# A change to a kernel

A Trainium2 kernel in Tile. Each change is traced through the code before it is run; then its result is given, and at the end why.

## The inputs

From the reference program:

~~~python
D_MODEL = 1024
BATCH = 1
SEQ = 512
DEPTH = 1
EPS = 1e-6
GLA_HEADS = 4
GLA_HDK = 48
GLA_HDV = 96
GLA_DK = GLA_HEADS * GLA_HDK
GLA_DV = GLA_HEADS * GLA_HDV
GLA_LR = 16
GLA_TAU = 16.0
GLA_CHUNK = 64
SB_HEADS = 6
SB_HD = 64
SB_W = SB_HEADS * SB_HD
SB_BLOCK = 128
POOL_WINDOWS = (2, 4, 8, 16)
POOL_GROUPS = 4
POOL_GC = 64
POOL_W = POOL_GROUPS * POOL_GC
POOL_MAX = 16
D_MIX = GLA_DV + SB_W + POOL_W
PROJ_SIZES = (GLA_DK, GLA_DK, GLA_DV, GLA_DV, GLA_LR, SB_W, SB_W, SB_W, POOL_W)
D_PROJ = GLA_DK * 2 + GLA_DV * 2 + GLA_LR + SB_W * 3 + POOL_W
MOE_GROUPS = 4
MOE_EPG = 8
N_EXPERTS = MOE_GROUPS * MOE_EPG
MOE_TOPK = 2
D_EXPERT = 256
PLE_DIM = 256
kernel_name = "hybrid_gla_stickbreak_pool_hmoe"
_drawn_inputs = setup_inputs
def setup_inputs(seed: int = 0) -> dict:
    key = jax.random.key(seed)
    ks = jax.random.split(key, 24)
    L, D = DEPTH, D_MODEL
    nrm = lambda k, shape, s: jax.random.normal(k, shape, jnp.float32) * s
    gain = lambda k, shape: 1.0 + 0.02 * jax.random.normal(k, shape, jnp.float32)
    return {
        "x": nrm(ks[0], (BATCH, SEQ, D), 1.0),
        "p": nrm(ks[1], (DEPTH, BATCH, SEQ, PLE_DIM), 1.0),
        "norm1_g": gain(ks[2], (L, D)),
        "w_in": nrm(ks[3], (L, D, D_PROJ), D ** -0.5),
        "gla_w_lr2": nrm(ks[4], (L, GLA_LR, GLA_DK), GLA_LR ** -0.5),
        "gla_b_lr": nrm(ks[5], (L, GLA_DK), 0.1),
        "gla_norm_g": gain(ks[6], (L, GLA_HDV)),
        "pool_w": nrm(ks[7], (L, POOL_GROUPS, POOL_GC, POOL_GC), POOL_GC ** -0.5),
        "pool_scale": gain(ks[8], (L, POOL_W)),
        "w_out": nrm(ks[9], (L, D_MIX, D), D_MIX ** -0.5),
        "norm2_g": gain(ks[10], (L, D)),
        "router_group_w": nrm(ks[11], (L, D, MOE_GROUPS), D ** -0.5),
        "router_group_b": nrm(ks[12], (L, MOE_GROUPS), 0.01),
        "router_exp_w": nrm(ks[13], (L, D, N_EXPERTS), D ** -0.5),
        "router_exp_b": nrm(ks[14], (L, N_EXPERTS), 0.01),
        "exp_w_gate": nrm(ks[15], (L, N_EXPERTS, D, D_EXPERT), D ** -0.5),
        "exp_w_up": nrm(ks[16], (L, N_EXPERTS, D, D_EXPERT), D ** -0.5),
        "exp_w_down": nrm(ks[17], (L, N_EXPERTS, D_EXPERT, D), D_EXPERT ** -0.5),
        "ple_norm_g": gain(ks[18], (L, D)),
        "ple_gate_w": nrm(ks[19], (L, D, D), D ** -0.5),
        "ple_gate_b": nrm(ks[20], (L, D), 0.01),
        "ple_proj_w": nrm(ks[21], (L, PLE_DIM, D), PLE_DIM ** -0.5),
        "final_norm_g": gain(ks[22], (D,)),
    }
def setup_inputs(seed=0):
    import zlib
    import numpy as np
    out = dict(_drawn_inputs(seed))
    spreads = {}
    factors = {'gla_norm_g': 14.157,
     'pool_scale': 11.63,
     'router_group_b': 8.0,
     'router_exp_b': 18.707,
     'ple_norm_g': 64.0,
     'ple_gate_b': 64.0,
     'final_norm_g': 8.01,
     'norm2_g': 4.388}
    for name, (base, spread) in spreads.items():
        noise = np.random.default_rng([zlib.crc32(name.encode()), seed]).standard_normal(out[name].shape)
        drawn = base * np.exp(spread * noise) if base else spread * noise
        out[name] = __import__('jax').numpy.asarray(drawn.astype(out[name].dtype))
    for name, factor in factors.items():
        out[name] = (out[name] * factor).astype(out[name].dtype)
    return out
~~~

## The kernel

This version passes the check below. Parts that the changes do not touch are left out, as marked.

~~~python
from contextlib import ExitStack, nullcontext
import concourse.bass as bass
import concourse.tile as tile
from concourse import mybir
from concourse._compat import with_exitstack
F32 = mybir.dt.float32
F32R = mybir.dt.float32r
BF = mybir.dt.bfloat16
I32 = mybir.dt.int32
U32 = mybir.dt.uint32
U8 = mybir.dt.uint8
AF = mybir.ActivationFunctionType
ALU = mybir.AluOpType
PSUM = bass.MemoryType.PSUM
P = 128
S = 512
D = 1024
NT = S // P
KC = D // P
EPS = 1e-6
NWP = 5
WO_EARLY = (4, 5, 6, 7)
WO_LATE = (3, 0, 1, 2)
ON_POOL = (0, 3, 7)
W_IN = (384, 400, 384, 384, 256, 384, 384)
FILL = (8, 3, 0, 1, 0, 1, 0, 1, 0, 1, 1, 1, 4, 2, 2, 2, 9)
# ... lines 27 to 32 stand in the diff
class Banks:
    USES = {"pj": (0, 1, 2), "z": (3, 4, 5, 6), "po": (7,),
            "pe": (0, 1, 2), "gu": (0, 1), "dn": (2, 3), "sc": (4, 5), "s4": (4, 5, 2, 3), "pg": (0, 1, 2, 3),
            "xt": (6,), "ht": (7,)}
    def __init__(self, pool):
        self.pool, self.n = pool, {}
    def __call__(self, name, use):
        i = self.n[use] = self.n.get(use, -1) + 1
        banks = self.USES[use]
        return self.pool.tile([P, 512], F32, name=name, tag=f"b{banks[i % len(banks)]}")
def rsqrt_cols(nc, pool, ms, n, tag, K):
    r = pool.tile([P, n], F32, name=tag, tag=tag, bufs=2)
    nc.gpsimd.tensor_tensor(r, ms, K["mhalf"][:, :n], ALU.pow)
    return r
def split(nc, h, l, src):
    nc.scalar.activation(h, src, AF.Copy)
    nc.vector.tensor_tensor(l, src, h.bitcast(F32), ALU.subtract)
def out_proj(nc, K, mixh, mixl, hf, t, ks):
    p = K["ps"]("po", "pj")
    n = 0
    ts_, hs = slice(t * P, (t + 1) * P), slice(hf * 512, hf * 512 + 512)
    for i, k in enumerate(ks):
        for a, b in ((mixh, 0), (mixh, 1), (mixl, 0)):
            nc.tensor.matmul(p, a[k][:, ts_], K["wo"][k][:, b, hs], start=(n == 0), stop=(n == 3 * len(ks) - 1))
            n += 1
        if i < len(ks) - 1:
            yield
    y = K["h1"][t][:, hs]
    nc.vector.tensor_tensor(y, y, p, ALU.add)
    yield
def mixers(ctx, tc, A, K, dbg):
    nc = tc.nc
    V, SC, PE, G = nc.vector, nc.scalar, nc.tensor, nc.gpsimd
    ident, mix, ps = K["ident"], K["mix"], K["ps"]
    sv = mix.tile([P, NT, 512], F32, name="sv", tag="m0")[:, :, :384]
    chunk = {}
    for i, js in ((3, (2, 3)), (1, (4, 5)), (2, (6, 7))):
        m = mix.tile([P, len(js), 2, S], F32R, name="mx", tag=f"m{i}")
        for n, j in enumerate(js):
# ... lines 72 to 75 left out
    pp = pctx.enter_context(tc.tile_pool(name="proj", bufs=1, side="left"))
    gectx = ExitStack()
    ge = gectx.enter_context(tc.tile_pool(name="ge", bufs=1, side="right"))
    gqT = ge.tile([P, 2, S], F32, name="gqT")
    gkT = ge.tile([P, 2, S], F32, name="gkT")
# ... lines 81 to 93 left out
    sb = sbctx.enter_context(tc.tile_pool(name="sb", bufs=1, side="right"))
    half = lambda name: sb.tile([P, 16 + S], F32, name=name, tag="half", bufs=4)
    sqk = {}
    skl = K["eu"].tile([P, 3, S], F32R, name="skl", tag="u7")
# ... lines 98 to 101 left out
    def pj():
        return ps("pj", "pj")
    def pz():
        return ps("z", "z")
    xh = [pp.tile([P, S], F32R, name=f"xh{i}") for i in range(KC)]
    xl = [pp.tile([P, S], F32R, name=f"xl{i}") for i in range(KC)]
# ... lines 108 to 117 stand in the diff
                split(nc, w[:, 0], w[:, 1], raw)
                wp.append(w)
    def piece(j, k):
        load_w(4 * j + k // 2 + NWP)
        w = wp[4 * j + k // 2]
        return w[:, 0, k % 2], w[:, 1, k % 2]
    xr = []
    for k in range(KC):
        tag, n = ("half", 4) if k < 7 else ("a", 2)
        xr.append(e_tile() if k < 3 else sb.tile([P, S], F32, name="xr", tag=tag, bufs=n))
        ld = nc.sync.dma_start(xr[k], A["xT"][k])
        if k % 2 == 0:
            load_w(k // 2 + 1)
        SC.activation(xh[k], xr[k], AF.Copy, scale=g1[:, k:k + 1])
        V.scalar_tensor_tensor(xl[k], xr[k], g1[:, k:k + 1], xh[k].bitcast(F32), ALU.mult, ALU.subtract)
    for k in range(KC):
        SC.activation(xr[k], xr[k], AF.Square)
        if k > 1:
            (G if k % 2 else V).tensor_tensor(xr[k % 2], xr[k % 2], xr[k], ALU.add)
    V.tensor_tensor(xr[0], xr[0], xr[1], ALU.add)
    with tc.issue_after(ld.ins):
        nc.sync.dma_start(ident, A["ident"])
        tri = sb.tile([P, 1280], F32, name="tri", tag="tl", bufs=2)[:, :256]
        nc.sync.dma_start(tri, A["triangles"])
        nc.sync.dma_start(mask, A["mask"])
        nc.sync.dma_start(wlr2, A["w_lr2"])
        nc.sync.dma_start(wpool, A["pool_w"])
        nc.sync.dma_start(pcol, A["pool_cols"])
        nc.sync.dma_start(pcorr, A["pool_corr"])
        nc.sync.dma_start(gng, bcast(A["gla_g"]))
    onec = pp.tile([P, 1], F32, name="onec")
    V.memset(onec, 1.0)
    ms = pp.tile([P, NT], F32, name="ms")
# ... lines 151 to 158 stand in the diff
    def rms_cols():
        pm = ps("pm", "po")
        for t in range(NT):
            PE.matmul(pm[:, t:t + 1], xr[0][:, t * P:(t + 1) * P], onec, start=True, stop=True)
        V.tensor_scalar(ms, pm[:, :NT], 1.0 / D, EPS, ALU.mult, ALU.add)
        G.tensor_tensor(rs, ms, K["mhalf"][:, :NT], ALU.pow)
    def rms_row():
        pr = ps("pr", "po")
        for t in range(NT):
            PE.transpose(pr[:, t * P:(t + 1) * P], rs[:, t:t + 1].to_broadcast([P, P]), ident)
        SC.activation(R, pr, AF.Copy)
    def proj_T(j, blocks, at={}):
        p = [pj() for _ in blocks]
        n = 0
        for k in range(KC):
            at.get(k, int)()
            wh, wl = piece(j, k)
            for a, b in ((wh, xh), (wh, xl), (wl, xh)):
                for (i, _, _), q in zip(blocks, p):
                    PE.matmul(q, a[:, i * P:(i + 1) * P], b[k], start=(n == 0), stop=(n == 3 * KC - 1))
                n += 1
        def rest():
            for (_, out, scale), q in zip(blocks, p):
                if isinstance(out, list):
                    for i, o in enumerate(out):
                        V.tensor_tensor(o, q[64 * i:64 * i + 64], R[64 * i:64 * i + 64], ALU.mult)
                elif scale is None:
                    V.tensor_tensor(out, q, R, ALU.mult)
                else:
                    V.scalar_tensor_tensor(out, q, scale, R, ALU.mult, ALU.mult)
        return rest
    def proj_tok(j, out, at={}, lr=None):
        p = [pz() if j == 1 else pj() for _ in range(3)] + [ps("po", "po") if j == 6 else pz()]
        n = 0
        for k in range(KC):
            at.get(k, int)()
            wh, wl = piece(j, k)
            for a, b in ((xh, wh), (xh, wl), (xl, wh)):
                for t in range(NT):
                    PE.matmul(p[t][:, :W_IN[j]], a[k][:, t * P:(t + 1) * P], b, start=(n == 0), stop=(n == 3 * KC - 1))
                n += 1
        for t in range(NT):
            SC.activation(out[:, t, :], p[t][:, :384], AF.Copy, scale=rs[:, t:t + 1])
            if lr is not None:
                SC.activation(lr[:, t, :16], p[t][:, 384:400], AF.Copy, scale=rs[:, t:t + 1])
    off = {2: 0, 3: 256, 1: 384, 0: 768}
    def sb_head(h, out):
        c, i0 = h // 2, h % 2
        own = slice(64 * i0, 64 * i0 + 64)
        q, kk, kl = sqk[c][:, i0], sqk[c][:, 2 + i0], skl[own, c]
        th = sb.tile([P, 1280], F32R, name="th", tag="th", bufs=2)
        tl = sb.tile([P, 1280], F32R, name="tl", tag="tl", bufs=2)
        a = out[i0] = sb.tile([P, 1280], F32, name="a", tag="a", bufs=2)
# ... lines 212 to 215 left out
        for blocks in ((2, 3), (1,), (0,)):
            z = ps("z", "z")
# ... lines 218 to 270 left out
    def pool_mix(c, u):
# ... lines 272 to 274 left out
        for i, d in enumerate(steps):
            nxt = w[i % 2]
            lo = 64 if i == len(steps) - 1 else 0
# ... lines 278 to 287 left out
        SC.activation(y, p, AF.Copy, scale=pcol[:, 2 + c:3 + c])
# ... lines 289 to 291 left out
        SC.activation(tmp, tmp, AF.Exp, scale=-1.0)
        SC.activation(tmp, tmp, AF.Ln, bias=1.0)
# ... lines 294 to 306 left out
    def qk(j, *which, at={}):
        src = [half("sq")[:, :S] for _ in which]
        out = proj_T(j, [(i, x, 0.125 if kind == "q" else None) for x, (i, kind, c) in zip(src, which)], at)
        def rest():
            out()
            for x, (i, kind, c) in zip(src, which):
                if c not in sqk:
                    sqk[c] = K["eu"].tile([P, 4, S], F32R, name="sqk", tag=f"u{4 + c}")
                for e in range(2):
                    own, other = slice(64 * e, 64 * e + 64), slice(64 - 64 * e, 128 - 64 * e)
                    if kind == "q":
                        q = sqk[c][:, e]
                        SC.activation(q[own], x[own], AF.Copy)
                        V.tensor_tensor(q[other], x[own], q[own].bitcast(F32), ALU.subtract)
                    else:
                        k = sqk[c][:, 2 + e]
                        SC.activation(k[own], x[own], AF.Copy)
                        SC.activation(k[other], x[own], AF.Copy)
                        V.tensor_tensor(skl[own, c], x[own], k[own].bitcast(F32), ALU.subtract)
        return rest
    with tc.manual_schedule(engines={mybir.EngineType.PE}):
        warm(9)
        rest = qk(0, (0, "q", 0), (1, "k", 0), (2, "q", 1), at={7: rms_cols})
# ... lines 330 to 361 left out
        for hf in range(2):
# ... lines 363 to 368 left out
    hp = ctx.enter_context(tc.tile_pool(name="hp", bufs=1, side="left"))
    h1 = K["h1"] = [hp.tile([P, D], F32, name=f"h1_{t}") for t in range(NT)]
# ... lines 371 to 374 left out
        for _ in range(n):
# ... lines 376 to 395 left out
    pe.enter_context(tc.manual_schedule(engines={mybir.EngineType.PE}))
# ... lines 397 to 434 left out
    for n in range(7):
# ... lines 436 to 441 left out
        for c in range(2):
            if n == 0:
                V.tensor_copy(ST[:, c, 0], p[:, c, :96])
            else:
                V.scalar_tensor_tensor(ST[:, c, n], ST[:, c, n - 1], E1[:, c, n * 64 + 63:n * 64 + 64], p[:, c, :96],
                                       ALU.mult, ALU.add)
        fill(FILL[2 + n])
    def heads(t):
        p = pz()
        for h in range(4):
            for par in range(2):
                r = slice(64 * par, 64 * par + 64)
                PE.matmul(p[r, 96 * h:96 * h + 96], att[h][r, t], gv[r, t, 96 * h:96 * h + 96],
                          start=(h == 0), stop=False, skip_group_check=True)
        for h in range(4):
            for par in range(2):
                n, c, i = 2 * t + par, h // 2, h % 2
                if n == 0:
                    continue
                PE.matmul(p[64 * par:64 * par + 64, 96 * h:96 * h + 96], gq2[i][:, c, n * 64:n * 64 + 64], ST[:, c, n - 1],
                          start=False, stop=False, skip_group_check=True)
        SC.activation(o[:, t, :], p[:, :384], AF.Copy)
        for h in range(4):
            SC.activation(spf[:, (h % 2) * 96:(h % 2) * 96 + 96], p[:, 96 * h:96 * h + 96], AF.Square, accum_out=oms[:, t, h:h + 1])
        V.tensor_scalar(oms[:, t], oms[:, t], 1.0 / 96, EPS, ALU.mult, ALU.add)
        ors = rsqrt_cols(nc, gl, oms[:, t], 4, "ors", K)
        V.tensor_tensor(hv(o[:, t]), hv(o[:, t]), ors[:, :, None].to_broadcast([P, 4, 96]), ALU.mult)
        V.tensor_tensor(o[:, t], gs[:, t], o[:, t], ALU.mult)
    def finish(t):
        p = ps("pt", "z")
        for c in range(3):
            PE.transpose(p[:, c * P:(c + 1) * P], o[:, t, c * P:(c + 1) * P], ident)
        pv = p[:, :384].rearrange("p (c n) -> p c n", c=3)
        ts_ = slice(t * P, (t + 1) * P)
        SC.activation(m[:, :, 0, ts_], pv[:, :2], AF.Copy)
        SC.activation(mixh[2][:, ts_], pv[:, 2], AF.Copy)
        V.tensor_tensor(m[:, :, 1, ts_], pv[:, :2], m[:, :, 0, ts_].bitcast(F32), ALU.subtract)
        V.tensor_tensor(mixl[2][:, ts_], pv[:, 2], mixh[2][:, ts_].bitcast(F32), ALU.subtract)
# ... lines 480 to 482 left out
    m = mix.tile([P, 2, 2, S], F32R, name="mx", tag="m0")
    for j in range(2):
        mixh[j], mixl[j] = m[:, j, 0], m[:, j, 1]
    for t in range(NT):
        finish(t)
        fill(FILL[13 + t])
    pe.close()
    if dbg:
        for i in range(8):
            dbg(f"mixh{i}", mixh[i].bitcast(F32))
            dbg(f"mixl{i}", mixl[i].bitcast(F32))
# ... lines 494 to 496 left out
def body(tc, A, out, dbg=None, stage=9):
    nc = tc.nc
    G = nc.gpsimd
    with ExitStack() as ctx:
        K = {}
        per = ctx.enter_context(tc.tile_pool(name="per", bufs=1, side="left"))
        K["mix"] = ctx.enter_context(tc.tile_pool(name="mix", bufs=1, side="right"))
        K["ident"] = per.tile([P, P], F32, name="ident")
        K["mhalf"] = per.tile([P, 16], F32, name="mhalf")
        G.memset(K["mhalf"], -0.5)
# ... lines 507 to 512 stand in the diff
def ffn(ctx, tc, A, K, mixh, mixl, out, dbg, stage):
    nc = tc.nc
# ... lines 515 to 521 stand in the diff
    ur = ctx.enter_context(tc.tile_pool(name="ur", bufs=1, side="right"))
    h1 = K["h1"]
    ring = [(ul, f"u{i}") for i in range(3, NL)] + [(K["eu"], f"u{k}") for k in WO_EARLY]
    ring += [(ul, "u2")] + [(ur, f"u{i}") for i in range(NR)]
    raw_slots = ring[NL - 4], (ul, "u2")
    wo_slots = [(ul, "u0"), (ul, "u1"), (mix, "m1"), (mix, "m2")]
    ring += wo_slots[:2]
    slot_of = {}
    def unit(dt, shape, slot=None):
        slot = slot or ring.pop(0)
        u = slot[0].tile(shape, dt, name="unit", tag=slot[1])
        slot_of[id(u)] = slot, u
        return u
    def free(*us):
        ring.extend(slot_of[id(u)][0] for u in us)
    def big(n, dt=F32, shape=(P, D)):
        return mw.tile(list(shape), dt, name="big", tag=f"big{n}")
    def xt_half(hf, dt=F32):
        return mw.tile([P, 4, P], dt, name="xT", tag=f"xT{hf}")
    order = ExitStack()
    order.enter_context(tc.manual_schedule(engines={mybir.EngineType.SP}))
    g2c = cw.tile([P, KC], F32, name="g2c")
    rw = cw.tile([P, KC, 36], F32, name="rw", tag="rw")
    rb = mw.tile([P, 36], F32, name="rb")
    cm = cw.tile([P, 3, P], BF, name="cm")
    io = cw.tile([P, 104], F32, name="io")
# ... lines 548 to 554 stand in the diff
        raws = [unit(F32, [P, 2, D], slot) for slot in raw_slots]
        for i, k in enumerate(WO_LATE):
            raw = raws[i // 2][:, i % 2]
            nc.sync.dma_start(raw, A["w_out"][k])
            wo[k] = unit(F32R, [P, 2, D], wo_slots[i])
            SC.activation(wo[k][:, 0], raw, AF.Copy)
            (V if i >= 2 else G).tensor_tensor(wo[k][:, 1], raw, wo[k][:, 0].bitcast(F32), ALU.subtract)
    def part(hf, t, ks):
        for _ in out_proj(nc, K, mixh, mixl, hf, t, ks):
            pass
    slab, loads = {}, []
    def load_units(m=96):
        while ring and m and len(slab) < 96:
            n, m = len(slab), m - 1
            n = n - n % 6 + (0, 3, 1, 4, 2, 5)[n % 6]
            slab[n] = unit(F32, [P, 2048])
            loads.append(nc.sync.dma_start(slab[n], A["w_exp"][n // 3, n % 3]).ins)
# ... lines 572 to 576 left out
    nc.sync.dma_start(g2c, A["norm2_c"])
    nc.sync.dma_start(rw, A["router_w"])
    nc.sync.dma_start(cmf, A["count_m"])
    nc.sync.dma_start(io, A["iotas"])
    nc.sync.dma_start(g3c, A["ple_norm_c"])
    load_units(3)
    nc.sync.dma_start(rb, bcast(A["router_b"]))
    load_units(2)
    pT = big(0)
    nc.sync.dma_start(pT, A["pT"])
    pW = unit(F32, [P, 2, D])
    nc.sync.dma_start(pW, A["ple_proj_w"])
    eo = [mix.tile([P, 2, D], F32, name="eo", tag=m) for m in ("m2", "m1")]
    def ple_steps():
        for j in range(8):
            t, hf = j // 2, j % 2
            p = ps("pe", "pe")
            for k in range(2):
                PE.matmul(p, pT[:, k * S + t * P:k * S + (t + 1) * P], pW[:, k, hf * 512:hf * 512 + 512], start=(k == 0), stop=(k == 1))
                if k:
                    e = SC.activation(eo[t // 2][:, t % 2, hf * 512:hf * 512 + 512], p, AF.Copy)
                yield e if k else None
    ple_left = ple_steps()
    def ple(n):
        return [next(ple_left) for _ in range(n)][-1]
    V.tensor_copy(cm.rearrange("p a b -> p (a b)"), cmf)
# ... lines 603 to 609 stand in the diff
    gp = mw.tile([P, NT, 8], F32, name="gp")
    V.memset(gp, -3.0e38)
    def small(name, n, dt=F32, bufs=2):
        return mw.tile([P, n], dt, name=name, tag=name, bufs=bufs)
    def zt(name):
        return ps(name, "z")
    rt_in = {}
    xg = []
    def route_in(t, hf):
        if hf == 0:
            rt_in[t] = small("ms2", 2), {}, ps("pl", "po")
        ms2, hT, pl = rt_in[t]
        hs = slice(hf * 512, hf * 512 + 512)
        p = zt("xt")
        for k in range(4):
            PE.transpose(p[:, k * P:(k + 1) * P], h1[t][:, (4 * hf + k) * P:(4 * hf + k + 1) * P], ident)
        hT[hf] = xt_half(hf)
        SC.activation(hT[hf].rearrange("p k n -> p (k n)"), p, AF.Copy)
        junk = mw.tile([P, 512], BF, name="junk", tag="hidT")
        SC.activation(junk, h1[t][:, hs], AF.Square, accum_out=ms2[:, hf:hf + 1])
    def logits(t, hf):
        ms2, hT, pl = rt_in[t]
        for k in range(4 * hf, 4 * hf + 4):
            PE.matmul(pl[:, :36], hT[hf][:, k % 4], rw[:, k], start=(k == 0), stop=(k == KC - 1))
    def route(t):
        (ms2, hT, pl), ms = rt_in[t], small("ms", 1)
        V.tensor_tensor(ms, ms2[:, 0:1], ms2[:, 1:2], ALU.add)
        V.tensor_scalar(ms, ms, 1.0 / D, EPS, ALU.mult, ALU.add)
        r = rsqrt_cols(nc, mw, ms, 1, "rs2", K)
        tn = xg[1] if t == NT - 1 else big(1)
        SC.activation(tn, h1[t], AF.Copy, scale=r)
        nc.sync.dma_start(tnd[t * P:(t + 1) * P, :], tn)
        yield
        lg = small("lg", 32)
        V.scalar_tensor_tensor(gp[:, t, :4], pl[:, :4], r, rb[:, :4], ALU.mult, ALU.add)
        V.scalar_tensor_tensor(lg, pl[:, 4:36], r, rb[:, 4:], ALU.mult, ALU.add)
        yield
        g8, gi = small("g8", 8, bufs=3), small("gi", 8, U32)
# ... lines 648 to 651 left out
        gf, oh = small("gf", 1), small("oh4", 4)
        V.tensor_copy(gf, gi[:, 0:1])
        yield
        V.tensor_scalar(oh, iota32[:, :4], gf, None, ALU.is_equal)
        V.tensor_scalar(gf, gf, 8.0, None, ALU.mult)
        yield
        pr, ein = small("pr", 32), small("ein", 8)
        V.tensor_tensor(pr.rearrange("p (g e) -> p g e", g=4), lg.rearrange("p (g e) -> p g e", g=4),
                        oh[:, :, None].to_broadcast([P, 4, 8]), ALU.mult)
        yield
        V.tensor_reduce(ein, pr.rearrange("p (g e) -> p e g", g=4), AX, ALU.add)
        yield
        e8, ei = small("e8", 8, bufs=3), small("ei", 8, U32)
# ... lines 665 to 668 left out
        id2 = small("id2", 2, bufs=3)
        V.tensor_scalar(id2, ei[:, 0:2], gf, None, ALU.add)
        yield
        c0 = small("c0", 32, bufs=3)
        V.tensor_scalar(c0, iota32, id2[:, 0:1], None, ALU.is_equal)
        yield
        V.scalar_tensor_tensor(Ab[:, t], iota32, id2[:, 1:2], c0, ALU.is_equal, ALU.add)
        chosen[t] = g8, e8, id2, c0
    def position(t):
# ... lines 678 to 681 left out
        V.scalar_tensor_tensor(posA[:, t], Ab[:, t], -1024.0, pp[:, :32], ALU.mult, ALU.add)
    def weights(t, g8, e8, id2, c0):
        few = small("few", 8, bufs=3)
        ngm, d, ed, gsum = (few[:, i:i + 1] for i in range(4))
        ge = few[:, 4:]
        V.tensor_scalar(ngm, g8[:, 0:1], -1.0, None, ALU.mult)
        V.tensor_tensor(d, e8[:, 1:2], e8[:, 0:1], ALU.subtract)
        SC.activation(ge, gp[:, t, :4], AF.Exp, bias=ngm, accum_out=gsum)
        SC.activation(ed, d, AF.Exp)
        yield
        wk, den = small("wk", 2), small("den", 1)
# ... lines 693 to 698 stand in the diff
        rt = lambda i: Rt[:, t, :, 2 * i:2 * i + 2]
        pe = lambda a: a.rearrange("p (i e) -> p i e", e=2)
        V.tensor_copy(rt(0), pe(cw))
        V.tensor_tensor(pe(c0), pe(cw), rt(0), ALU.subtract)
        V.tensor_copy(rt(1), pe(c0))
# ... lines 704 to 706 left out
    def run(steps, n=99):
        for _ in range(n):
# ... lines 709 to 711 left out
    with tc.manual_schedule(engines={mybir.EngineType.PE}):
        for hf in range(2):
# ... lines 714 to 728 left out
        ring.append((mix, "m3"))
        logits(*halves[-3])
        route_in(*halves[-1])
    if dbg:
        for t in range(NT):
            dbg(f"h1{t}", h1[t])
        dbg("posA", posA.rearrange("p t e -> p (t e)"))
# ... lines 736 to 744 stand in the diff
    xTs = {}
    def slot_sums(i, c0, c1):
        p = ps("sl", "ht")
        for t in range(NT):
            PE.matmul(p[:, c0:c1], Dm[i][:, t].rearrange("p e s -> p (e s)"), Rt[:, t, i, c0:c1], start=(t == 0), stop=(t == NT - 1))
        V.tensor_copy(SL[:, i % 4, c0:c1], p[:, c0:c1])
    def one_hot(i, t):
        if t == 0:
            Dm[i] = mw.tile([P, NT, 2, 64], BF, name="Dm", tag="Dm")
# ... lines 754 to 760 stand in the diff
                             bounds_check=S - 1, oob_is_err=False)
    def slots_of(i):
        for t in range(NT):
            one_hot(i, t)
# ... lines 765 to 774 stand in the diff
        for k in range(4):
            PE.transpose(p[:, k * P:(k + 1) * P], xg[i % 2][:, (4 * hf + k) * P:(4 * hf + k + 1) * P], ident)
        V.tensor_tensor(xTs[i, hf], p.rearrange("p (a b) -> p a b", a=4),
                        g2c[:, 4 * hf:4 * hf + 4, None].to_broadcast([P, 4, P]), ALU.mult)
    hid_, out_, DTs = {}, {}, {}
    def gate_up(i, between):
        w = [[slab[6 * i + 3 * e + j] for j in range(3)] for e in range(2)]
        gu = ps("gu", "gu")
        for k in range(KC):
            for e in range(2):
                PE.matmul(gu[64 * e:64 * e + 64], xTs[i, k // 4][:, k % 4, 64 * e:64 * e + 64], w[e][k // 4][:, 512 * (k % 4):512 * (k % 4) + 512],
                          start=(k == 0), stop=(k == KC - 1))
            if k < KC - 1:
                between(k)
        sg, hid = mw.tile([P, 256], F32, name="sg", tag="hidT"), cw.tile([P, 256], F32, name="hid", tag="rw")
        SC.activation(sg, gu[:, :256], AF.Silu)
        V.scalar_tensor_tensor(hid, sg, wsl[:, i:i + 1], gu[:, 256:], ALU.mult, ALU.mult)
        hid_[i] = w, hid
        between(KC - 1)
    def onehot_T(i):
# ... lines 795 to 813 stand in the diff
                for e in range(2):
# ... lines 815 to 843 stand in the diff
        if k in ON_POOL:
            G.tensor_tensor(raw, raw, g.to_broadcast([P, D]), ALU.mult)
            G.tensor_tensor(w[:, 1], raw, w[:, 0].bitcast(F32), ALU.subtract)
        else:
            V.scalar_tensor_tensor(w[:, 1], raw, g, w[:, 0].bitcast(F32), ALU.mult, ALU.subtract)
    order.enter_context(tc.manual_schedule(engines={mybir.EngineType.PE}))
    with tc.manual_schedule(engines={mybir.EngineType.DVE}):
# ... lines 851 to 872 left out
        G.memset(xg[1], 0.0)
# ... lines 874 to 883 left out
    for hf in range(2):
        gather_T(0, hf)
    done = ple(1)
    with tc.issue_after(done.ins):
        SC.preload_act_table_set("silu_and_others")
    free(pW)
    hold = dram.tile([1, 1], I32, name="hold")
    nc.sync.dma_start(hold, idx[:1, 1:2])
# ... lines 892 to 941 stand in the diff
            V.tensor_scalar(ms, m, 1.0 / D, EPS, ALU.mult, ALU.add)
        else:
            V.scalar_tensor_tensor(ms, m, 1.0 / D, ms, ALU.mult, ALU.add)
        return ms
# ... lines 946 to 952 stand in the diff
        hs = slice(hf * 512, hf * 512 + 512)
        SC.activation(hT[t][:, 0, hs], p, AF.Copy)
        return lambda: V.tensor_tensor(hT[t][:, 1, hs], p, hT[t][:, 0, hs].bitcast(F32), ALU.subtract)
    def rms(t):
        m2 = small("pm", 2)
        for hf in range(2):
            SC.activation(junk[:, hf], h1[t][:, hf * 512:hf * 512 + 512], AF.Square, accum_out=m2[:, hf:hf + 1])
        ms = mean_sq(mean_sq(None, m2[:, 0:1]), m2[:, 1:2])
        rh[t] = rsqrt_cols(nc, mw, ms, 1, "rsp", K)
    def prep(t):
        for hf in range(2):
            turn(t, hf)()
        rms(t)
    def gate(t, p, k, hs, ab, start, stop):
        ks = slice(k * P, k * P + P)
# ... lines 968 to 974 stand in the diff
            first(j, p, hs)
            g = h3[hf][:, c:c + n]
            V.scalar_tensor_tensor(g, p, rh[t], rows[:, 0, hs], ALU.mult, ALU.add)
            SC.activation(g, g, AF.Sigmoid)
            V.tensor_tensor(g, g, eo[t // 2][:, t % 2, hs], ALU.mult)
            V.tensor_tensor(g, g, h1[t][:, hs], ALU.add)
            SC.activation(junk[:, hf, c:c + n], g, AF.Square, accum_out=m[:, j:j + 1])
            V.tensor_tensor(ot[:, hs], g, rows[:, 1, hs], ALU.mult)
            ms = mean_sq(ms, m[:, j:j + 1])
        r = rsqrt_cols(nc, mw, ms, 1, "rsl", K)
        SC.activation(ot[:, :512], ot[:, :512], AF.Copy, scale=r)
        nc.scalar.dma_start(out[t * P:(t + 1) * P, :512], ot[:, :512])
        V.tensor_scalar(ot[:, 512:], ot[:, 512:], r, None, ALU.mult)
        nc.sync.dma_start(out[t * P:(t + 1) * P, 512:], ot[:, 512:])
    def last(t, at={}):
        def products(j, p, hs):
            for k in range(KC):
                at.get((j, k), int)()
# ... lines 993 to 1067 stand in the diff
    V.scalar_tensor_tensor(cws, posA, CAP - 1024.0, cws, ALU.is_ge, ALU.mult)
    om, on = mw.tile([P, 1], BF, name="om"), mw.tile([1, 1], I32, name="on")
    omx = small("omx", 1)
    V.tensor_reduce(omx, cws, mybir.AxisListType.XY, ALU.max)
    V.tensor_scalar(om, omx, 0.0, None, ALU.is_gt)
    po = ps("pov", "xt")
# ... lines 1074 to 1076 left out
    def overflow():
        ocd = dram.tile([32, P, NT], F32, name="ocd")
        for t in range(NT):
            nc.sync.dma_start(ocd.rearrange("e p t -> p e t")[:, :, t], cws[:, t])
        with tc.For_i(0, 32, 1) as e:
            w = [unit(F32, [P, 2048], ov_slots[j]) for j in range(3)]
            for j in range(3):
                nc.sync.dma_start(w[j], A["w_exp"][bass.ds(e, 1), j].rearrange("o p n -> (o p) n"))
            oc = mw.tile([P, NT], F32, name="oc")
            nc.sync.dma_start(oc, ocd[bass.ds(e, 1)].rearrange("o p n -> (o p) n"))
            for t in range(NT):
                xr = big(0)
                nc.sync.dma_start(xr, tnd[t * P:(t + 1) * P, :])
                xT = [xt_half(hf) for hf in range(2)]
                for hf in range(2):
                    p = ps("xt", "xt")
# ... lines 1093 to 1096 left out
                gu = ps("gu", "gu")
                for k in range(KC):
                    PE.matmul(gu, xT[k // 4][:, k % 4], w[k // 4][:, 512 * (k % 4):512 * (k % 4) + 512], start=(k == 0), stop=(k == KC - 1))
                sg, hid = mw.tile([P, 256], F32, name="sg", tag="hidT"), cw.tile([P, 256], F32, name="hid", tag="rw")
                SC.activation(sg, gu[:, :256], AF.Silu)
                V.scalar_tensor_tensor(hid, sg, oc[:, t:t + 1], gu[:, 256:], ALU.mult, ALU.mult)
                pT = ps("ht", "ht")[:, :256].rearrange("p (f n) -> p f n", f=2)
                hT = mw.tile([P, 2, P], F32, name="hidT", tag="hidT")
                for f in range(2):
                    PE.transpose(pT[:, f], hid[:, f * P:(f + 1) * P], ident)
                SC.activation(hT, pT, AF.Copy)
                for hf in range(2):
                    dn = ps("dn", "dn")
                    for f in range(2):
                        PE.matmul(dn, hT[:, f], w[2][:, 1024 * f + 512 * hf:1024 * f + 512 * hf + 512],
                                  start=(f == 0), stop=(f == 1))
                    y = h1[t][:, 512 * hf:512 * hf + 512]
# ... lines 1114 to 1121 stand in the diff
    g = {k: np.asarray(v) for k, v in inp.items()}
    d = {}
    x = g["x"].reshape(S, D)
    d["x"] = x
    d["xT"] = np.ascontiguousarray(x.T.reshape(KC, P, S))
    cols = lambda v: np.ascontiguousarray(v.reshape(-1, P).T)
# ... lines 1128 to 1131 left out
    for s in sizes:
        parts.append(w[:, off:off + s])
# ... lines 1134 to 1143 left out
    d["w_in"] = np.zeros((7, P, KC, 400), f)
    for j, c in enumerate(chunks):
        d["w_in"][j, :, :, :W_IN[j]] = np.concatenate(c, 1).reshape(KC, P, W_IN[j]).transpose(1, 0, 2)
    wl = np.zeros((4, 32, 256), f)
# ... lines 1148 to 1150 left out
    wp = np.zeros((P, 2, P), f)
    for i in range(4):
        r = slice(64 * (i % 2), 64 * (i % 2) + 64)
        wp[r, i // 2, r] = g["pool_w"][0, i]
    d["pool_w"] = wp
# ... lines 1156 to 1163 left out
    same = (i[:, None] // 64) == (i[None, :] // 64)
# ... lines 1165 to 1167 left out
    d["w_out"] = g["w_out"][0].reshape(KC, P, D)
    d["norm2_c"] = cols(g["norm2_g"])
    rw = np.concatenate([g["router_group_w"][0], g["router_exp_w"][0]], 1)
    d["router_w"] = np.ascontiguousarray(rw.reshape(KC, P, 36).transpose(1, 0, 2))
# ... lines 1172 to 1176 left out
    io = np.zeros((P, 104), f)
# ... lines 1178 to 1199 left out
def kernel(**inputs):
# ... lines 1201 to 1205 left out
    arrays, A = {}, {}
    for n, a in packed.items():
        a = np.ascontiguousarray(a)
        arrays[f"in_{n}_dram"] = a
        A[n] = nc.dram_tensor(f"in_{n}_dram", a.shape, mybir.dt.from_np(a.dtype), kind="ExternalInput").ap()
# ... lines 1211 to 1215 left out
~~~

## The check

Each version is built for the chip and then run in the instruction-level simulator with its race detector on. The run must end, and the outputs must be finite and agree with the reference within bounds. A version can fail by a data race, a semaphore race, a deadlock, NaN or inf, wrong values, a read of memory that it has not written, or a refusal by the build. The simulator fills memory that was never written with NaN and refuses most reads of bytes that still belong to an earlier tile. Tile gives a tile its slot at its first write; tiles of one tag take their slots in the order in which the code first writes them, while other ready work may be reordered; a deadlock over slots is found when the kernel is built.

## Change 1, to the kernel above

~~~diff
--- before.py
+++ after.py
@@ -27,6 +27,7 @@
 PLE = (2, 1, 2, 3, 1, 2)
 AHEAD = 3
 NR, NL = 4, 9
+CLEAR = (9, 10, 11, 12)
 CAP = 64
 def bcast(ap, parts=P):
     return bass.AP(tensor=ap.tensor, offset=ap.offset, ap=[[0, parts]] + [list(a) for a in ap.ap])
@@ -108,10 +109,15 @@
     g1 = pp.tile([P, KC], F32, name="g1")
     nc.scalar.dma_start(g1, A["norm1_g"])
     wp = []
+    zeros = K["eu"].tile([P, 2048], F32, name="zero", tag="u6")
+    G.memset(zeros[:, 256:], 0.0)
     def load_w(upto):
         with tc.high_priority() if len(wp) > 3 else nullcontext():
             while len(wp) < min(upto, 28):
                 j, k0 = len(wp) // 4, 2 * (len(wp) % 4)
+                if len(wp) in CLEAR:
+                    n = 256 * CLEAR.index(len(wp))
+                    nc.sync.dma_start(K["yd"][n:n + 256, :].rearrange("(p a) n -> p (a n)", a=2), zeros)
                 raw = pp.tile([P, 2, 400], F32, name="wraw", tag="wraw", bufs=3)[:, :, :W_IN[j]]
                 nc.sync.dma_start(raw, A["w_in"][j][:, k0:k0 + 2, :W_IN[j]])
                 w = pp.tile([P, 2, 2, 400], F32R, name="wp", tag="wp", bufs=NWP)[:, :, :, :W_IN[j]]
@@ -151,8 +157,8 @@
     rs = pp.tile([P, NT], F32, name="rs")
     R = pp.tile([P, S], F32, name="R")
     def warm(n):
-        z = K["eu"].tile([P, 512], BF, name="zero", tag="u6")
-        V.memset(z, 0.0)
+        V.memset(zeros[:, :256], 0.0)
+        z = zeros.bitcast(BF)[:, :512]
         p = pj()
         for _ in range(n):
             PE.matmul(p, z[:, :P], z, start=True, stop=True)
@@ -507,6 +513,8 @@
         K["eu"] = ctx.enter_context(tc.tile_pool(name="eu", bufs=1, side="left"))
         K["ps"] = Banks(ctx.enter_context(tc.tile_pool(name="ps", bufs=1, space=PSUM)))
         nc.scalar.preload_act_table_set("natural_log_exp_and_others")
+        K["dram"] = ctx.enter_context(tc.tile_pool(name="dram", bufs=1, space=bass.MemoryType.DRAM))
+        K["yd"] = K["dram"].tile([2 * S, D], F32, name="yd")
         mixh, mixl = mixers(ctx, tc, A, K, dbg)
         if stage >= 1:
             ffn(ctx, tc, A, K, mixh, mixl, out, dbg, stage)
@@ -515,7 +523,7 @@
     V, SC, PE, G = nc.vector, nc.scalar, nc.tensor, nc.gpsimd
     AX = mybir.AxisListType.X
     ident, mix = K["ident"], K["mix"]
-    dram = ctx.enter_context(tc.tile_pool(name="dram", bufs=1, space=bass.MemoryType.DRAM))
+    dram, yd = K["dram"], K["yd"]
     ul = ctx.enter_context(tc.tile_pool(name="ul", bufs=1, side="left"))
     cw = ctx.enter_context(tc.tile_pool(name="cw", bufs=1, side="left"))
     mw = ctx.enter_context(tc.tile_pool(name="mw", bufs=1, side="left"))
@@ -548,7 +556,7 @@
     g3c = cw.tile([P, KC], F32, name="g3c")
     stri, ones, identb = cm[:, 0], cm[:, 1], cm[:, 2]
     iota32, iota64 = io[:, 0:32], io[:, 32:96]
-    cmf = cw.tile([P, 384], F32, name="cmf", tag="cmf")
+    cmf = cw.tile([P, 448], F32, name="cmf", tag="cmf")[:, :384]
     ps = K["ps"]
     wo = K["wo"]
     def load_wo():
@@ -603,7 +611,7 @@
     V.tensor_tensor(rw, rw, g2c[:, :, None].to_broadcast([P, KC, 36]), ALU.mult)
     tnd = dram.tile([S, D], F32, name="tnd")
     Ab = mw.tile([P, NT, 32], BF, name="Ab")
-    pr_ = cw.tile([P, 384], F32, name="pr", tag="cmf")
+    pr_ = cw.tile([P, 448], F32, name="pr", tag="cmf")
     posA = pr_[:, :128].rearrange("p (t e) -> p t e", t=NT)
     Rt = pr_[:, 128:].bitcast(BF).rearrange("p (t i c) -> p t i c", t=NT, i=16)
     V.tensor_copy(Rt[:, :, :, 6:8], io[:, 96:104].rearrange("p (t o c) -> p t o c", t=NT, o=1).to_broadcast([P, NT, 16, 2]))
@@ -693,6 +701,7 @@
         V.scalar_tensor_tensor(den, ed, 1.0, gsum, ALU.add, ALU.mult)
         V.reciprocal(wk[:, 0:1], den)
         V.tensor_tensor(wk[:, 1:2], ed, wk[:, 0:1], ALU.mult)
+        V.tensor_scalar(Rt[:, t, :, 8:10], iota32.rearrange("p (i e) -> p i e", e=2), id2[:, 1:2], float(S), ALU.is_equal, ALU.mult)
         c1 = cw = small("c1", 32)
         V.tensor_scalar(c1, iota32, id2[:, 1:2], wk[:, 1:2], ALU.is_equal, ALU.mult)
         V.scalar_tensor_tensor(cw, c0, wk[:, 0:1], c1, ALU.mult, ALU.add)
@@ -736,9 +745,10 @@
     if stage < 2:
         return
     Dm = {}
-    SL = mw.tile([P, 4, 8], F32, name="SL")
+    SL = mw.tile([P, 4, 10], F32, name="SL")
     wsl = mw.tile([P, 16], F32, name="wsl")
     idx = mw.tile([P, 16], I32, name="idx")
+    idy = mw.tile([P, 16], I32, name="idy")
     xg2 = mix.tile([P, 2, D], F32, name="xg", tag="m0")
     xg += [xg2[:, 0], xg2[:, 1]]
     G.memset(xg[0], 0.0)
@@ -754,7 +764,7 @@
         V.tensor_tensor(Dm[i][:, t], iota64[:, None, :].to_broadcast([P, 2, 64]),
                         posA[:, t, 2 * i:2 * i + 2, None].to_broadcast([P, 2, 64]), ALU.is_equal)
     def fetch(i):
-        slot_sums(i, 6 if i < 2 else 0, 8)
+        slot_sums(i, 6 if i < 2 else 0, 8 if i < 2 else 10)
         V.scalar_tensor_tensor(idx[:, i:i + 1], SL[:, i % 4, 6:7], 1024.0, SL[:, i % 4, 7:8], ALU.add, ALU.add)
         G.indirect_dma_start(out=xg[i % 2], out_offset=None, in_=tnd,
                              in_offset=bass.IndirectOffsetOnAxis(ap=idx[:, i:i + 1], axis=0),
@@ -765,10 +775,13 @@
         fetch(i)
     def slot_weights(i):
         if i < 2:
-            slot_sums(i, 0, 6)
+            slot_sums(i, 0, 10)
+        no = small("no", 1)
+        V.tensor_tensor(no, SL[:, i % 4, 6:7], SL[:, i % 4, 7:8], ALU.add)
         for e in range(2):
             r = slice(64 * e, 64 * e + 64)
             V.tensor_reduce(wsl[r, i:i + 1], SL[r, i % 4, :6].rearrange("p (c e) -> p e c", e=2)[:, e], AX, ALU.add)
+            V.scalar_tensor_tensor(idy[r, i:i + 1], SL[r, i % 4, 8 + e:9 + e], 1024.0, no[r], ALU.add, ALU.add)
     def gather_T(i, hf):
         xTs[i, hf] = xt_half(hf)
         p = ps("xt", "dn" if hf else "xt")
@@ -795,19 +808,18 @@
         pD = ps("pD", "xt").bitcast(BF)[:, :512].rearrange("p (t n) -> p t n", t=NT)
         for t in range(NT):
             PE.transpose(pD[:, t], Dm[i][:, t].rearrange("p e s -> p (e s)"), identb)
-        def rest():
-            DTs[i] = mw.tile([P, NT, P], F32R, name="DT", tag="DT") if i < 15 else xt_half(0, F32R)
-            SC.activation(DTs[i], pD, AF.Copy)
-        return rest
-    def down(i, between=lambda n: None):
+        DTs[i] = xt_half(0, F32R)
+        SC.activation(DTs[i], pD, AF.Copy)
+    def down(i):
         w, hid = hid_[i]
         pT = ps("ht", "ht")[:, :256].rearrange("p (f n) -> p f n", f=2)
         hT = mw.tile([P, 2, P], F32, name="hidT", tag="hidT")
         for f in range(2):
             PE.transpose(pT[:, f], hid[:, f * P:(f + 1) * P], ident)
         SC.activation(hT, pT, AF.Copy)
-        between(0)
         o = out_[i] = []
+        if i < 15:
+            o = big(i % 2)
         for hf in range(2):
             dn = ps("dn", "dn")
             for f in range(2):
@@ -815,29 +827,31 @@
                     PE.matmul(dn[64 * e:64 * e + 64], hT[:, f, 64 * e:64 * e + 64],
                               w[e][2][:, 1024 * f + 512 * hf:1024 * f + 512 * hf + 512],
                               start=(f == 0), stop=(f == 1))
+            if i < 15:
+                SC.activation(o[:, 512 * hf:512 * hf + 512], dn, AF.Copy)
+                continue
             o2 = big(hf, F32R, (P, 2, 512))
             oh, ol = o2[:, 0], o2[:, 1]
             SC.activation(oh, dn, AF.Copy)
-            if hf:
-                between(2)
             V.tensor_tensor(ol, dn, oh.bitcast(F32), ALU.subtract)
             o.append((oh, ol))
-            if not hf:
-                between(1)
-    def scatter(i, j, use="sc"):
-        DT, o, t, hf = DTs[i], out_[i], j // 2, j % 2
-        sc = ps("sc", use)
+        if i < 15:
+            G.indirect_dma_start(out=yd, out_offset=bass.IndirectOffsetOnAxis(ap=idy[:, i:i + 1], axis=0), in_=o, in_offset=None,
+                                 bounds_check=2 * S - 1, oob_is_err=False)
+    def scatter(j):
+        t, hf = j // 2, j % 2
+        sc = ps("sc", "sc")
         for q in range(2):
-            PE.matmul(sc, DT[:, t], o[hf][q], start=(q == 0), stop=(q == 1))
+            PE.matmul(sc, DTs[15][:, t], out_[15][hf][q], start=(q == 0), stop=(q == 1))
         y = h1[t][:, 512 * hf:512 * hf + 512]
-        return lambda: V.tensor_tensor(y, y, sc, ALU.add)
+        V.tensor_tensor(y, y, sc, ALU.add)
     gr, gw = [], {}
     def gate_load():
         for j in range(4):
             gr.append(unit(F32, [P, 2, D]))
             nc.sync.dma_start(gr[j], A["ple_gate_w"][:, 2 * j:2 * j + 2])
     def gate_hi(k):
-        w = gw[k] = unit(F32R, [P, 2, D], gw_slots[k])
+        w = gw[k] = unit(F32R, [P, 2, D])
         SC.activation(w[:, 0], gr[k // 2][:, k % 2], AF.Copy, scale=g3c[:, k:k + 1])
     def gate_lo(k):
         w, raw, g = gw[k], gr[k // 2][:, k % 2], g3c[:, k:k + 1]
@@ -892,50 +906,63 @@
     load_units()
     def between(i):
         def go(k):
-            if i > 0 and k in (3, 5, 7):
-                scatter(i - 1, k - 3)()
-                scatter(i - 1, k - 2)()
             if k == (0 if i else 3) and i + 2 < 16:
                 slots_of(i + 2)
-            if k == 4:
+            if k == 4 and i < 2:
                 for t in range(NT):
                     one_hot(i, t)
             if k == (2 if i > 1 else 6):
                 slot_weights(i)
             if k == 5 and i + 1 < 16:
                 gather_T(i + 1, 0)
+            if i == 14 and k == 3:
+                split_gate(0, 1)
+            if i == 15 and k == 3:
+                split_gate(2, 3)
+            if i == 15 and k == 5:
+                onehot_T(i)
+                split_gate(4, 5)
         return go
-    def behind(i):
-        rest = []
-        def go(n):
-            if n == 0:
-                rest.append(onehot_T(i))
-            if n < 2 and i > 0:
-                scatter(i - 1, 6 + n)()
-            if n == (0 if i == 15 else 1):
-                rest[0]()
-        return go
+    ys = []
+    def split_gate(*ks):
+        for k in ks:
+            gate_hi(k)
+            gate_lo(k)
+        free(gr[ks[0] // 2])
+    def add_y(t):
+        y = ys[t]
+        if t == 0:
+            V.tensor_tensor(h1[t], h1[t], y[:, 0], ALU.add)
+            V.tensor_tensor(h1[t], h1[t], y[:, 1], ALU.add)
+        else:
+            G.tensor_tensor(y[:, 0], y[:, 0], y[:, 1], ALU.add)
+            V.tensor_tensor(h1[t], h1[t], y[:, 0], ALU.add)
     ends = ExitStack()
     for i in range(16):
-        if i == 15:
+        if i == 14:
             ends.enter_context(tc.manual_schedule(engines={mybir.EngineType.Activation, mybir.EngineType.DVE}))
         gate_up(i, between(i))
         free(*(slab[6 * i + n] for n in (0, 3, 1, 4)))
+        if i == 12:
+            gate_load()
+        if i == 15:
+            split_gate(6, 7)
         load_units()
         if i < 15:
             gather_T(i + 1, 1)
-            down(i, behind(i))
+        down(i)
         free(slab[6 * i + 2], slab[6 * i + 5])
         load_units()
         if i == 14:
-            gate_load()
             rows = mix.tile([P, 2, D], F32, name="rows", tag="m0")
-            nc.sync.dma_start(rows[:, 0], bcast(A["ple_gate_b"]))
-            nc.sync.dma_start(rows[:, 1], bcast(A["final_norm_g"]))
-    ring += [slot_of[id(u)][0] for u in gr]
-    gw_slots, tT_slots, ov_slots = ring[:KC], ring[KC + 1:KC + 1 + NT], ring[KC + 1 + NT:KC + NT + 4]
-    junk = unit(F32, [P, 2, 512], ring[KC])
-    h3s = unit(F32, [P, 4, 512], ring[KC + NT + 4])
+            for t in range(NT):
+                ys.append(unit(F32, [P, 2, D]))
+                nc.sync.dma_start(ys[t], yd.rearrange("(r n) d -> n r d", r=2)[t * P:(t + 1) * P])
+                if t == 0:
+                    nc.sync.dma_start(rows[:, 0], bcast(A["ple_gate_b"]))
+                    nc.sync.dma_start(rows[:, 1], bcast(A["final_norm_g"]))
+    ov_slots = ring[:4]
+    junk, h3s = (unit(F32, shape, slot) for shape, slot in zip(([P, 2, 512], [P, 4, 512]), ring[4:]))
     def mean_sq(ms, m):
         if ms is None:
             ms = small("ms", 1)
@@ -946,7 +973,7 @@
     hT, rh = {}, {}
     def turn(t, hf):
         if hf == 0:
-            hT[t] = unit(F32R, [P, 2, D], tT_slots[t])
+            hT[t] = unit(F32R, [P, 2, D], slot_of[id(ys[t])][0])
         p = ps("xt", "xt" if hf else "ht")
         for k in range(4):
             PE.transpose(p[:, k * P:(k + 1) * P], h1[t][:, (4 * hf + k) * P:(4 * hf + k + 1) * P], ident)
@@ -968,7 +995,7 @@
         for n, (a, b) in enumerate(ab):
             PE.matmul(p, hT[t][:, a, ks], gw[k][:, b, hs], start=start and n == 0, stop=stop and n == len(ab) - 1)
     def finish(t, pieces, first=lambda j, p, hs: None):
-        m, ms, ot = small("lm", 4), None, big(t % 2)
+        m, ms, ot = small("lm", 4), None, unit(F32, [P, D], ov_slots[t % 2])
         h3 = [h3s[:, 2 * (t % 2) + hf] for hf in range(2)]
         for j, (hf, c, n, p) in enumerate(pieces):
             hs = slice(hf * 512 + c, hf * 512 + c + n)
@@ -993,75 +1020,20 @@
                 gate(t, p, k, hs, ((0, 0), (0, 1), (1, 0)), k == 0, k == KC - 1)
         pieces = [(0, 0, 512), (1, 0, 512)] if t < NT - 1 else [(0, 0, 512), (1, 0, 256), (1, 256, 256)]
         finish(t, [(hf, c, n, ps("pg", "pg")[:, :n]) for hf, c, n in pieces], products)
-    def tail(t0):
-        for t in range(t0, NT):
-            last(t, {(0, 4): lambda: prep(t + 1)} if t + 1 < NT else {})
-    def sums(*js):
-        for j in js:
-            scatter(15, j, "s4")()
-    def behind_hid(n):
-        behind(15)(n)
-        if n == 1:
-            gate_hi(0)
-            gate_lo(0)
-        if n == 2:
-            sums(0)
-    pg = [ps("pg", "pg") for _ in range(2)]
-    def gate_0(k, ab):
+    def tail(sums=lambda t: None):
+        sums(0)
+        prep(0)
+        for t in range(NT):
+            last(t, {(0, 1): lambda: sums(t + 1), (0, 5): lambda: prep(t + 1)} if t + 1 < NT else {})
+    def sums(t):
+        add_y(t)
         for hf in range(2):
-            gate(0, pg[hf], k, slice(hf * 512, hf * 512 + 512), ab, k == 0 and ab[0] == (0, 0), k == KC - 1 and ab[0] == (0, 1))
-    def early(*ks):
-        for k in ks:
-            gate_0(k, ((0, 0), (1, 0)))
-    down(15, behind_hid)
-    sums(2)
-    add = scatter(15, 4, "s4")
-    gate_hi(1)
-    lo = [turn(0, 0)]
-    sums(1)
-    lo[0]()
-    add()
-    sums(6, 3)
-    gate_hi(2)
-    lo.append(turn(0, 1))
-    early(0)
-    gate_lo(1)
-    lo[1]()
-    gate_hi(3)
-    gate_lo(3)
-    early(1)
-    sums(5)
-    gate_hi(4)
-    gate_lo(2)
-    early(2)
-    gate_lo(4)
-    early(3)
-    gate_hi(5)
-    sums(7)
-    gate_hi(6)
-    gate_lo(5)
-    early(4, 5)
-    gate_hi(7)
-    gate_lo(6)
-    gate_lo(7)
-    rms(0)
-    early(6)
-    lo = [turn(1, hf) for hf in range(2)]
-    early(7)
-    for f in lo:
-        f()
-    rms(1)
-    for k in range(KC):
-        gate_0(k, ((0, 1),))
+            scatter(2 * t + hf)
     SC.preload_act_table_set("sigmoid_and_others")
-    finish(0, [(hf, 0, 512, pg[hf]) for hf in range(2)])
+    tail(sums)
     ends.close()
-    if dbg:
-        for t in range(NT):
-            dbg(f"h2{t}", h1[t])
-    tail(1)
     order.close()
-    cws = mw.tile([P, NT, 32], F32, name="cws", tag="DT")
+    cws = mw.tile([P, NT, 32], F32, name="cws", tag="Dm")
     cwe = cws.rearrange("p t (i e) -> p t i e", e=2)
     V.tensor_tensor(cwe, Rt[:, :, :, 0:2], Rt[:, :, :, 2:4], ALU.add)
     V.tensor_tensor(cwe, cwe, Rt[:, :, :, 4:6], ALU.add)
@@ -1114,8 +1086,7 @@
                     V.tensor_tensor(y, y, dn, ALU.add)
     with tc.If(n_over > 0):
         overflow()
-        prep(0)
-        tail(0)
+        tail()
 def pack(inp):
     import numpy as np
     f = np.float32
~~~

### Trace

1. Hunks in order.
   - `CLEAR` constant.
   - `zeros` [P,2048] F32 on eu tag u6, plus four SP stores into `yd` inside `load_w`.
   - `warm` uses the first 256 words of `zeros`.
   - DRAM pool and `yd` [1024,1024] move to `body`, and `ffn` takes them from `K`.
   - `cmf`/`pr` grow from 384 to 448 words, so `Rt` gets c=10.
   - `weights` writes Rt 8:10.
   - `SL` widens to 10, and `idy` is new.
   - `fetch` and `slot_weights` take wider columns; tag "no" is new.
   - `onehot_T` and the PE scatter remain for i=15 only; other pairs scatter by indirect DMA from big0/big1.
   - Gate weights are split during i=14 and 15 from `ring`; `ys` units load `yd`.
   - `ot` moves to `ov_slots`, the tail is rebuilt, `cws` goes to tag "Dm", and overflow ends in `tail()`.

2. Clearing `yd`. Trips 9, 10, 11, 12 give n = 0, 256, 512, 768. Each covers 256 rows as [128, 2048], so all 1024 rows are covered. The source needs both memsets. `G.memset(zeros[:, 256:])` is first, and `warm(9)` memsets `[:256]` before `qk(0…)`. The initial loads stop at len(wp)=4, and index 9 is reached only when 4j+k//2+5 ≥ 10, at j=1, k=2. Every read therefore comes after both writes.

3. Can `sqk[2]` (tag u6) be first written before the last read of `zeros`? Index 12 loads at 4j+k//2 = 8, i.e. piece(2,0). The j=0 call handles c = 0, 0, 1 only, and j=1 is the 400-wide block. So c=2 comes from j≥2, and its `rest()` runs after that block's pieces. The store is traced first and no slot cycle follows. `sqk` is 4*512*4 = 8192 B, the same as `zeros`, so u6 does not grow. Lines 98 to 101 and 330 to 361 (`e_tile`, any further `warm` call) are left out.

4. `z = zeros.bitcast(BF)[:, :512]` is 1024 bytes, exactly the `[:256]` F32 words that DVE writes. No unwritten byte is read.

5. Rt size: 448-128 = 320 words = 640 bf16 = 4*16*10, matching t=4, i=16, c=10. Columns 0:6 are weights, 6:8 token parts, 8:10 the flag. The values 0 and 512 are exact in bf16. `iota32` viewed as [P,16,2] matches `Rt[:, t, :, 8:10]`. The pointer scalar is F32 `id2`, and `weights` already read it, so its lifetime is hardly longer.

6. Who writes Rt 8:10 before it is read? `fetch(0)` and `fetch(1)` stop at column 8. From i=2 (traced at i=0, k=3) the sums run to 10, and columns 0:6 of that same span already needed `weights`. For i<2, `slot_sums(i, 0, 10)` runs at k=6 after `one_hot(i, t)` rebuilt Dm at k=4. For i≥2, SL[i%4] holds all ten columns; the next write to that entry is fetch(i+4), traced at i+2. Dropping the rebuild for i≥2 therefore removes no needed Dm.

7. Index values. An occupied slot has `idx` = token = SL6+SL7+1024, and `idy` adds 512 for second choice, giving 0..1023. An empty slot gives 1024, above `bounds_check=2 * S - 1` = 1023, so it is skipped. Column `8 + e` on half e selects expert 2i+e. Can two partitions name one row? A row is (choice, token), a token has one first and one second expert, and a slot holds one token. Rows are unique within a DMA and between DMAs. The Trainium skill's DMA page loses data for repeated indices within one scatter DMA, and there are none here.

8. Ordering on `yd`: zero stores (SP), 15 scatters (GpSimd), then loads (SP). The DMA page orders nothing by queue, so semaphores must do it. All name one tracked DRAM tile, and the scatter names the whole of `yd`, so zero before scatter, scatter before scatter and scatter before load are all edges. The load is traced after `down(14)`. Rows never scattered (overflow tokens, experts 30 and 31) are zero by step 2.

9. Source `o = big(i % 2)`: two ACT halves write all 1024 columns, then the DMA reads. down(15) reuses big0 and big1 and waits for scatters 14 and 13. Those need only earlier work. No cycle.

10. Ring count. The slots are 6+4+1+4+2 = 17, plus (mix, m3) = 18. Before iteration 12, 90 slabs are loaded.
    - i=12: 4 freed go to `gr`, then 2 freed load slabs 90 and 93.
    - i=13: 4 freed finish the 96, then 2 remain.
    - i=14, k=3: gw0 and gw1 take those 2, and gr0 is freed (1). Frees of 4 and 2 make 7; `ys` takes 4, leaving 3.
    - i=15: gw2, gw3 leave 1, +gr1 = 2; gw4, gw5 leave 0, +gr2 = 1; +4 = 5; gw6, gw7 leave 3, +gr3 = 4; +2 = 6.
    - `ring[:4]` and two more for junk and h3s: exact.

11. Do those slots release in time under the manual orders? gw2=slab 88 and gw3=slab 86 are last read by gate_up(14) and down(14), before gate_up(15) on PE. gw5 takes gr1, whose last reader is GpSimd `gate_lo(3)`, which waits only for earlier ACT work. gw7 takes slab 90, already used by gate_up(15). ys[0] takes gr0, read only at i=14. On SP nothing after the `ys` loads is needed by gate_up(15), because its slabs were queued at i=12 and 13.

12. DTs[15] takes xT0 at k=5 of gate_up(15). xTs[15,0] is last read at k=3, and k≥4 uses xT1. Dm[15] survives because no later Dm is made until `cws` (512 B in a 1024 B slot), after the transposes.

13. Tail. `sums(0)`, `prep(0)`; then in last(t), sums(t+1) at k=1 and prep(t+1) at k=5. `hT[t]` reuses ys[t]'s slot, and `add_y(t)` reads ys before `turn(t)` writes. `rsp` has two buffers, and rh[t+2] comes after finish(t). Banks: pg b0-b3, sc b4/b5, turn b7/b6, all distinct. `ot` left the big tags, which out_[15] holds through sums(3).

14. Overflow: `tail()` uses the no-op sums, so y is not added twice. hT and ot find their slots by stored tags. Space: +256 B for cmf, small growth in SL, idy and no, against 2048 B of tag DT removed. New DVE operands share start partitions, and GpSimd adds touch SBUF only.

15. Weighing: no fault survives. The riskiest new access is the scatter to `yd`, closed by the tracked whole-tile destination, unique rows and `bounds_check=2 * S - 1`. The remaining doubt is the lifetime of u6 in lines left out. Forecast: it should pass.

Verdict before the run: it passes the check (chance of passing: 83 in 100).

### Result

The version passed the check. It also gave the right result on a Trainium2 chip.

## Why change 1 passed

A near version deadlocked:

~~~text
DeadlockException: Deadlock detected!
Tile big_4066 (needed by I-4129, InstTensorTensor from kernel.py::1009) is waiting for a slot of tag 'big0' of pool 'mw' (bufs=1); all of that tag's slots are held by big_4016.
If the tiles on a line above must be live at the same time, raise bufs= for their tag or give some of them another tag.
  line 1183, in kernel: with tile.TileContext(nc, schedule_with_timeline_sim=True) as tc:
~~~

From that version to this one:

~~~diff
--- before.py
+++ after.py
@@ -996,5 +996,5 @@
             PE.matmul(p, hT[t][:, a, ks], gw[k][:, b, hs], start=start and n == 0, stop=stop and n == len(ab) - 1)
     def finish(t, pieces, first=lambda j, p, hs: None):
-        m, ms, ot = small("lm", 4), None, big(t % 2)
+        m, ms, ot = small("lm", 4), None, unit(F32, [P, D], ov_slots[t % 2])
         h3 = [h3s[:, 2 * (t % 2) + hf] for hf in range(2)]
         for j, (hf, c, n, p) in enumerate(pieces):
~~~

The place most likely to break is the output tile `ot`. `down(15)` stores its results in `big(hf, F32R, (P, 2, 512))`, and `scatter(j)` reads them as `out_[15][hf]`. The new `tail` spreads those reads out: `last(t)` calls `sums(t + 1)`, so `sums(2)` and `sums(3)` come after `finish(0)` has begun writing `ot`.

This version writes `ot` into `ov_slots[t % 2]`. By recount these are slabs 93 and 91, last read by `gate_up(15)`.

The near version used `big(t % 2)`. Counting from its hunk header, the line named in the message is `V.tensor_tensor(ot[:, hs], g, rows[:, 1, hs], ALU.mult)`. It waited for the single `big0` slot, held by `big_4016`, most likely `out_[15][0]`. That slot is free only after `scatter(6)` in `sums(3)`. Engine order is fixed for DVE, and `scatter(6)` needs a bank freed by the DVE add of `scatter(4)`, which stands behind the waiting write. That is the likely cycle.

The deciding rule comes from the message: a `bufs=1` tag must be released before its next tile is written. In the kernel before the change, all eight scatter sums of pair 15 were issued before `finish(0)`, so `big` was safe there.

The trace in hindsight. Step 13 decided it: "`ot` left the big tags, which out_[15] holds through sums(3)" names exactly the line that separates the two versions, though it does not follow the cycle through DVE. Recounted: 18 ring slots, 90 slabs before i=12, six left at the end, 640 bf16 in `Rt`, 8192 B for tag u6. The pass settles the doubt in step 3, which rested on left-out lines, about the build and the simulator; step 8's edges rest on Tile tracking `yd` as one tile, and the race detector found nothing against that. The chip run separately gave the right result.

To carry over. When a change moves the reads of a `bufs=1` tile later, past other work in a fixed engine order, check every new tile of the same tag first written between those reads.
